# A change to a kernel

A Trainium2 kernel in Tile. Each change is traced through the code before it is run; then its result is given, and at the end why.

## The inputs

From the reference program:

~~~python
D_MODEL = 1024
BATCH = 1
SEQ = 1024
DEPTH = 1
PLE_DIM = 256
HEAD_DIM = 64
DIFF_HEADS = 4
DIFF_QK = 2 * HEAD_DIM
DIFF_V = 2 * HEAD_DIM
DIFF_WIDTH = DIFF_HEADS * DIFF_V
DIL_HEADS = 8
DIL_WIDTH = DIL_HEADS * HEAD_DIM
DIL_PATTERNS = ((128, 1), (512, 4), (2048, 16))
MIX_WIDTH = DIFF_WIDTH + DIL_WIDTH
Q_BLOCK = 128
NORM_EPS = 1e-6
MASK_VALUE = -1e30
IN_SPLIT_SIZES = (
    DIFF_HEADS * DIFF_QK,
    DIFF_HEADS * DIFF_QK,
    DIFF_WIDTH,
    DIL_WIDTH,
    DIL_WIDTH,
    DIL_WIDTH,
    MIX_WIDTH,
)
IN_WIDTH = sum(IN_SPLIT_SIZES)
IN_SPLIT_IDX = tuple(int(v) for v in np.cumsum(IN_SPLIT_SIZES)[:-1])
kernel_name = "hymba_diff_dilated_alibi_ple_encoder"
_drawn_inputs = setup_inputs
def setup_inputs(seed: int = 0) -> dict:
    key = jax.random.key(seed)
    ks = jax.random.split(key, 20)
    f32 = jnp.float32
    def gain(k, n):
        return 1.0 + 0.02 * jax.random.normal(k, (DEPTH, n), f32)
    return {
        "x": jax.random.normal(ks[0], (BATCH, SEQ, D_MODEL), f32),
        "p": jax.random.normal(ks[1], (DEPTH, BATCH, SEQ, PLE_DIM), f32),
        "mix_norm_g": gain(ks[2], D_MODEL),
        "w_in": jax.random.normal(ks[3], (DEPTH, D_MODEL, IN_WIDTH), f32) * D_MODEL ** -0.5,
        "diff_q_norm_g": gain(ks[4], HEAD_DIM),
        "diff_k_norm_g": gain(ks[5], HEAD_DIM),
        "lambda_q1": 0.1 * jax.random.normal(ks[6], (DEPTH, HEAD_DIM), f32),
        "lambda_k1": 0.1 * jax.random.normal(ks[7], (DEPTH, HEAD_DIM), f32),
        "lambda_q2": 0.1 * jax.random.normal(ks[8], (DEPTH, HEAD_DIM), f32),
        "lambda_k2": 0.1 * jax.random.normal(ks[9], (DEPTH, HEAD_DIM), f32),
        "diff_sub_norm_g": gain(ks[10], DIFF_V),
        "dil_q_norm_g": gain(ks[11], HEAD_DIM),
        "dil_k_norm_g": gain(ks[12], HEAD_DIM),
        "w_out": jax.random.normal(ks[13], (DEPTH, MIX_WIDTH, D_MODEL), f32) * MIX_WIDTH ** -0.5,
        "ple_norm_g": gain(ks[14], D_MODEL),
        "w_ple_gate": jax.random.normal(ks[15], (DEPTH, D_MODEL, D_MODEL), f32) * D_MODEL ** -0.5,
        "w_ple_proj": jax.random.normal(ks[16], (DEPTH, PLE_DIM, D_MODEL), f32) * PLE_DIM ** -0.5,
    }
def setup_inputs(seed=0):
    import zlib
    import numpy as np
    out = dict(_drawn_inputs(seed))
    spreads = {}
    factors = {'mix_norm_g': 4.633,
     'diff_q_norm_g': 8.0,
     'diff_k_norm_g': 8.0,
     'lambda_q1': 7.445,
     'lambda_k2': 8.0,
     'diff_sub_norm_g': 24.464,
     'dil_q_norm_g': 8.0,
     'dil_k_norm_g': 8.0,
     'ple_norm_g': 200.0,
     'p': 3.675,
     'w_ple_gate': 5.254,
     'w_ple_proj': 3.681}
    for name, (base, spread) in spreads.items():
        noise = np.random.default_rng([zlib.crc32(name.encode()), seed]).standard_normal(out[name].shape)
        drawn = base * np.exp(spread * noise) if base else spread * noise
        out[name] = __import__('jax').numpy.asarray(drawn.astype(out[name].dtype))
    for name, factor in factors.items():
        out[name] = (out[name] * factor).astype(out[name].dtype)
    return out
~~~

## The kernel

This version passes the check below. Parts that the changes do not touch are left out, as marked.

~~~python
from contextlib import ExitStack
import concourse.bass as bass
import concourse.tile as tile
from concourse import mybir
from concourse.masks import make_identity
from concourse._compat import with_exitstack
F32 = mybir.dt.float32
F32R = mybir.dt.float32r
F16 = mybir.dt.float16
I32 = mybir.dt.int32
AF = mybir.ActivationFunctionType
ALU = mybir.AluOpType
AX = mybir.AxisListType
PSUM = bass.MemoryType.PSUM
DRAM = bass.MemoryType.DRAM
P = 128
S = 1024
D = 1024
NT = 8
EPS = 1e-6
LAM_INIT = 0.2
# ... lines 22 to 37 stand in the diff
@with_exitstack
def tile_hybrid_layer(ctx: ExitStack, tc, xT, w_att, w_z, w_o, w_g, w_p, pT, vec, lamv, tdil, tdiff, outT):
    nc = tc.nc
    V, A, G, T = nc.vector, nc.scalar, nc.gpsimd, nc.tensor
    cst = ctx.enter_context(tc.tile_pool(name="cst", bufs=1, reuse_waits="tile"))
    drm = ctx.enter_context(tc.tile_pool(name="drm", bufs=1, space=DRAM))
    small = ctx.enter_context(tc.tile_pool(name="small", bufs=2, reuse_waits="tile"))
# ... lines 45 to 49 left out
    A.dma_start(vec_sb, vec)
    lam_sb = cst.tile([P, 4, 64], F32, name="lam_sb")
    A.dma_start(lam_sb.rearrange("p a b -> p (a b)"), lamv.broadcast_to([P, 256]))
# ... lines 53 to 60 left out
    V.reduce_sum(lsum, lprod, axis=AX.X)
    A.activation(lsum, lsum, AF.Exp)
# ... lines 63 to 67 left out
        V.tensor_scalar(out=y.bitcast(I32), in0=a.bitcast(I32), scalar1=1, scalar2=None, op0=ALU.arith_shift_right)
        V.tensor_scalar(out=y.bitcast(I32), in0=y.bitcast(I32), scalar1=-1.0, scalar2=float(0x5F3759DF), op0=ALU.mult, op1=ALU.add)
        for _ in range(steps):
# ... lines 71 to 73 left out
    qk_d = {n: drm.tile([2, 4, P, S], F32, name=f"{n}_d") for n in ("bq", "bk", "dq", "dk")}
    bv_d = drm.tile([S, 8, 128], F32, name="bv_d")
    dv_d = drm.tile([S, 4, 256], F32, name="dv_d")
    zs_d = drm.tile([4, P, S], F32, name="zs_d")
    rs_d = drm.tile([NT, P], F32, name="rs_d")
    st_d = drm.tile([4, 8, S], F32, name="st_d")
    f_d = drm.tile([2, 8, S], F32, name="f_d")
    sub_d = drm.tile([4, NT, P], F32, name="sub_d")
    def split(hi, lo, src, engine=None):
        A.copy(hi, src)
        (engine or V).tensor_sub(lo, src, hi.bitcast(F32))
    def pool(name, bufs=1, **kw):
# ... lines 86 to 92 stand in the diff
    def qk_scale(n):
        return {"bq": qgain[:, 0:1], "dq": qgain[:, 1:2], "bk": vec_sb[:, C_BK : C_BK + 1], "dk": vec_sb[:, C_DK : C_DK + 1]}[n]
    def qk_factor(n, ss, g):
        fac = small.tile([P, NT, g], F32, tag="fac", name=f"fac_{n}")
        tmp = small.tile([P, NT, g], F32, tag="factmp", name=f"factmp_{n}")
        ssn = small.tile([P, NT, g], F32, tag="facs", name=f"facs_{n}")
        V.tensor_mul(ssn, ss, r2[:, :, None].broadcast_to([P, NT, g]))
        V.tensor_scalar(out=ssn, in0=ssn, scalar1=1.0 / 64, scalar2=EPS, op0=ALU.mult, op1=ALU.add)
        newton(fac, ssn, tmp)
        V.tensor_mul(fac, fac, rstd[:, :, None].broadcast_to([P, NT, g]))
        return fac
    with ExitStack() as pa:
# ... lines 105 to 110 stand in the diff
            wr = wp.tile([P, 512], F32, tag="wraw", bufs=6, name=f"wr_{c}_{d}")
            nc.sync.dma_start(wr, w_att[d * P : (d + 1) * P, c * 512 : (c + 1) * 512])
            wh = wp.tile([P, 512], F32R, tag="whi", bufs=13, name=f"wh_{c}_{d}")
            wl = wp.tile([P, 512], F32R, tag="wlo", bufs=13, name=f"wl_{c}_{d}")
            split(wh, wl, wr)
            return wh, wl
        def mm3(ps, t, d, w):
            ts_ = slice(t * P, (t + 1) * P)
# ... lines 119 to 121 left out
        def finish_bv(t, ps):
            vt = ap_.tile([P, 8, 2, 64], F32R, tag="vt", bufs=4, name=f"vt_{t}")
            psv = ps.rearrange("p (h w) -> p h w", h=8)
            A.activation(vt[:, :, 0, :], psv, AF.Copy, scale=rstd[:, t : t + 1])
            V.scalar_tensor_tensor(out=vt[:, :, 1, :], in0=psv, scalar=rstd[:, t : t + 1], in1=vt[:, :, 0, :].bitcast(F32), op0=ALU.mult, op1=ALU.subtract)
            nc.sync.dma_start(bv_d[t * P : (t + 1) * P].rearrange("t h w -> t (h w)"), vt.rearrange("p h a w -> p (h a w)").bitcast(F32))
        def qk_raw(c, t, ps, ss):
            raw = ap_.tile([P, 512], F32, tag="raw", bufs=9, name=f"raw_{c}_{t}")
            A.copy(raw, ps)
            sq = ap_.tile([P, 512], F32, tag="sq", bufs=2, name=f"sq_{c}_{t}")
            G.tensor_mul(sq, raw, raw)
            V.reduce_sum(ss[:, t, :], sq.rearrange("p (g w) -> p g w", g=8), axis=AX.X)
            return raw
        def qk_finish(c, raws, ss):
# ... lines 136 to 138 left out
            for half in range(2):
                hi = ap_.tile([P, 4, 512], F32R, tag="qkhi", name=f"hi_{n}_{half}")
                lo = ap_.tile([P, 4, 512], F32R, tag="qklo", name=f"lo_{n}_{half}")
                for tt in range(4):
                    t = 4 * half + tt
                    raw = raws[t]
                    rv = raw.rearrange("p (g w) -> p g w", g=8)
                    G.tensor_mul(rv, rv, fac[:, t, :, None].broadcast_to([P, 8, 64]))
                    tp = ps_t.tile([P, 4, P], F32, tag="t", name=f"tp_{n}_{t}")
                    for f in range(4):
                        T.transpose(tp[:, f, :], raw[:, f * P : (f + 1) * P], ident)
                    ts_ = slice(tt * P, (tt + 1) * P)
                    A.activation(hi[:, :, ts_], tp, AF.Copy, scale=gain)
                    V.scalar_tensor_tensor(out=lo[:, :, ts_], in0=tp, scalar=gain, in1=hi[:, :, ts_].bitcast(F32), op0=ALU.mult, op1=ALU.subtract)
                for s_, tl in enumerate((hi, lo)):
                    nc.sync.dma_start(qk_d[n][s_][:, :, half * 512 : half * 512 + 512].rearrange("f p t -> p f t"), tl.bitcast(F32))
        ps0 = [ps_mm.tile([P, 512], F32, tag="mm", name=f"mm_0_{t}") for t in range(6)]
        w0 = []
        for d in range(8):
            xt = ap_.tile([P, S], F32, tag="vt", bufs=4, name=f"xt_{d}")
            A.dma_start(xt, xT[d * P : (d + 1) * P, :])
            w0.append(w_tiles(0, d))
            g = vec_sb[:, C_G1 + d : C_G1 + d + 1]
            A.activation(h_hi[:, d, :], xt, AF.Copy, scale=g)
            V.scalar_tensor_tensor(out=h_lo[:, d, :], in0=xt, scalar=g, in1=h_hi[:, d, :].bitcast(F32), op0=ALU.mult, op1=ALU.subtract)
            if d == 0:
                A.activation(acc, xt, AF.Square)
            else:
                sqx = ap_.tile([P, S], F32, tag="vt", bufs=4, name=f"sqx_{d}")
                A.activation(sqx, xt, AF.Square)
                G.tensor_add(acc, acc, sqx)
            for t in range(6):
                mm3(ps0[t], t, d, w0[d])
        pst = ps_t.tile([P, 4, P], F32, tag="t", name="tp_ms")
# ... lines 173 to 177 left out
        V.tensor_scalar(out=ms, in0=pstf[:, 0:NT], scalar1=1.0 / D, scalar2=EPS, op0=ALU.mult, op1=ALU.add)
        newton(rstd, ms, mst)
        V.tensor_mul(r2, rstd, rstd)
        pst2 = ps_t.tile([P, 4, P], F32, tag="t", name="tp_rs")
# ... lines 182 to 184 left out
        nc.sync.dma_start(rs_d, rrow)
        w_next = w0
        for c in range(3):
# ... lines 188 to 191 left out
            for t in range(NT):
# ... lines 193 to 200 left out
                else:
                    raws.append(qk_raw(c, t, ps, ss))
                if t == 5 and c < 2:
                    w_next = [w_tiles(c + 1, d) for d in range(8)]
            if c < 2:
# ... lines 206 to 215 stand in the diff
            for c in range(6):
                n, part = ("dq", "dk", "dv")[c // 2], c % 2
                col = 1536 + c * 256
                wt = []
                for b in range(4):
                    wr = wp.tile([P, 2, 256], F32, tag="wraw", bufs=3, name=f"w2r_{c}_{b}")
                    nc.sync.dma_start(wr, w_att[b * 256 : (b + 1) * 256, col : col + 256].rearrange("(a p) n -> p a n", p=P))
                    wh = wp.tile([P, 2, 256], F32R, tag="whi", bufs=6, name=f"w2h_{c}_{b}")
                    wl = wp.tile([P, 2, 256], F32R, tag="wlo", bufs=6, name=f"w2l_{c}_{b}")
                    split(wh, wl, wr)
                    wt.append((wh, wl))
# ... lines 227 to 230 left out
                for tp_ in range(4):
                    ps = ps_m.tile([P, 2, 256], F32, tag="m", name=f"mm2_{c}_{tp_}")
                    for a in range(2):
                        ts_ = slice((2 * tp_ + a) * P, (2 * tp_ + a + 1) * P)
# ... lines 235 to 239 left out
                    if n == "dv":
                        vt = ap_.tile([P, 2, 2, 2, P], F32R, tag="vt", bufs=2, name=f"vt2_{c}_{tp_}")
                        for a in range(2):
                            t = 2 * tp_ + a
                            psv = ps[:, a, :].rearrange("p (h w) -> p h w", h=2)
                            A.activation(vt[:, a, :, 0, :], psv, AF.Copy, scale=rstd[:, t : t + 1])
                            V.scalar_tensor_tensor(out=vt[:, a, :, 1, :], in0=psv, scalar=rstd[:, t : t + 1], in1=vt[:, a, :, 0, :].bitcast(F32), op0=ALU.mult, op1=ALU.subtract)
                        nc.sync.dma_start(dv_d[2 * tp_ * P : (2 * tp_ + 2) * P, 2 * part : 2 * part + 2, :].rearrange("(a p) h w -> p a (h w)", p=P), vt.rearrange("p a h l w -> p a (h l w)").bitcast(F32))
                    else:
                        raw = ap_.tile([P, 2, 256], F32, tag="raw", bufs=5, name=f"raw2_{c}_{tp_}")
                        A.copy(raw, ps)
                        sq = ap_.tile([P, 2, 256], F32, tag="sq", bufs=1, name=f"sq2_{c}_{tp_}")
                        G.tensor_mul(sq, raw, raw)
                        V.reduce_sum(ss[:, 2 * tp_ : 2 * tp_ + 2, :].rearrange("p a g -> p (a g)"), sq.rearrange("p a (g w) -> p (a g) w", g=4), axis=AX.X)
                        raws.append(raw)
                    yield
                if n != "dv":
                    gain = qk_scale(n)
                    fac = qk_factor(f"{n}{part}", ss, 4)
                    if n == "dq":
# ... lines 260 to 262 left out
                    for half in range(2):
                        hi = ap_.tile([P, 2, 512], F32R, tag="qkhi", name=f"hi2_{c}_{half}")
                        lo = ap_.tile([P, 2, 512], F32R, tag="qklo", name=f"lo2_{c}_{half}")
                        for b in range(2):
                            tp_ = 2 * half + b
                            raw = raws[tp_]
                            rv = raw.rearrange("p a (g w) -> p (a g) w", g=4)
                            G.tensor_mul(rv, rv, fac[:, 2 * tp_ : 2 * tp_ + 2, :].rearrange("p a g -> p (a g)")[:, :, None].broadcast_to([P, 8, 64]))
                            tp = ps_t.tile([P, 2, 2, P], F32, tag="t", name=f"tp2_{c}_{tp_}")
                            for f in range(2):
                                for a in range(2):
                                    T.transpose(tp[:, f, a, :], raw[:, a, f * P : (f + 1) * P], ident)
                            tv = tp.rearrange("p f a w -> p f (a w)")
                            ts_ = slice(b * 256, (b + 1) * 256)
                            A.activation(hi[:, :, ts_], tv, AF.Copy, scale=gain)
                            V.scalar_tensor_tensor(out=lo[:, :, ts_], in0=tv, scalar=gain, in1=hi[:, :, ts_].bitcast(F32), op0=ALU.mult, op1=ALU.subtract)
                        for s_, tl in enumerate((hi, lo)):
                            nc.sync.dma_start(qk_d[n][s_][2 * part : 2 * part + 2, :, half * 512 : half * 512 + 512].rearrange("f p t -> p f t"), tl.bitcast(F32))
                    yield
        nt_, ct_ = {}, {}
        def load_head(h):
            ft, rows = h // 2, slice(64 * (h % 2), 64 * (h % 2) + 64)
            qn = bp.tile([P, S], F32R, tag="qn", name=f"qn_{h}")
            kn = bp.tile([P, 2, S + 128], F32R, tag="kn", name=f"kn_{h}")
            nc.sync.dma_start(qn.bitcast(F32), qk_d["bq"][:, ft, rows, :])
            for s_ in range(2):
                nc.sync.dma_start(kn[:, s_, 64 : 64 + S].bitcast(F32), qk_d["bk"][s_, ft, rows, :][None].broadcast_to([2, 64, S]))
            G.memset(kn[:, :, 0:64].bitcast(F32), 0.0)
            G.memset(kn[:, :, S + 64 : S + 128].bitcast(F32), 0.0)
            vn = bp.tile([P, 9, P], F32R, tag="vn", name=f"vn_{h}")
            G.memset(vn[0:64, 0, :].bitcast(F32), 0.0)
            G.memset(vn[64:128, 8, :].bitcast(F32), 0.0)
# ... lines 295 to 301 left out
            G.tensor_copy(qc, qn.bitcast(F32).rearrange("p (j r) -> p r j", r=4))
            for s_ in range(2):
                KCOPY.tensor_copy(kc[:, s_], kn[:, s_, 64 : 64 + S].bitcast(F32).rearrange("p (j r) -> p r j", r=4))
# ... lines 305 to 310 left out
        def soft(ps, tabs, h, kind, idx, name):
            sp = bp.tile([P, 2, 256], F32, tag="sp", bufs=4, name=name)
            for a in range(2):
# ... lines 314 to 316 left out
                A.activation(sp[:, a, :], sp[:, a, :], AF.Exp, bias=nm, scale=-1.0, accum_out=stats[:, 2 * kind + 1, col : col + 1])
            return sp
        def split_pt(ps, nb, name, zero=None):
            ph = bp.tile([P, 4, P], F32R, tag="ph", bufs=3, name=f"ph_{name}")
            pl = bp.tile([P, 4, P], F32R, tag="pl", bufs=3, name=f"pl_{name}")
            if zero is not None:
                G.memset(ph[:, zero, :].bitcast(F32), 0.0)
                G.memset(pl[:, zero, :].bitcast(F32), 0.0)
            split(ph[:, nb, :], pl[:, nb, :], ps[:, nb, :])
            return ph, pl
        def fold(h, ps, cols, dsts, name):
            own = slice(64 * (h % 2), 64 * (h % 2) + 64)
            other = slice(64 - 64 * (h % 2), 128 - 64 * (h % 2))
            tmp = bp.tile([P, 512], F32, tag="fold", bufs=2, name=name)
            A.copy(tmp[own, cols], ps[other, cols])
            for dst, cs in dsts:
                V.tensor_add(dst, ps[own, cs], tmp[own, cs])
        def group1(h):
            qn, kn, vn, tb = nt_[h]
            own = slice(64 * (h % 2), 64 * (h % 2) + 64)
            oo = bp.tile([P, S], F32, tag="os", bufs=2, name=f"oo1_{h}")
            e = {}
            po = None
            for u in range(5):
                if u < 4:
                    ps = ps_s.tile([P, 2, 256], F32, tag="s", name=f"s1_{h}_{u}")
                    for a in range(2):
                        q = 2 * u + a
                        for s_ in range(2):
                            T.matmul(ps[:, a, :], qn[:, q * P : (q + 1) * P], kn[:, s_, q * P : q * P + 256], start=(s_ == 0), stop=(s_ == 1))
                    tabs = [tb[:, o : o + 256] for o in (256 if u == 0 else 0, 512 if u == 3 else 0)]
                    e[u] = soft(ps, tabs, h, 0, 2 * u, f"e1_{h}_{u}")
                pt = ps_t.tile([P, 4, P], F32, tag="t", name=f"t1_{h}_{u}")
                if u > 0:
                    T.transpose(pt[:, 0, :], e[u - 1][:, 1, 128:256], ident)
                if u < 4:
                    T.transpose(pt[:, 1, :], e[u][:, 0, 0:128], ident)
                    T.transpose(pt[:, 2, :], e[u][:, 0, 128:256], ident)
                    T.transpose(pt[:, 3, :], e[u][:, 1, 0:128], ident)
                nb = slice(1, 4) if u == 0 else slice(0, 1) if u == 4 else slice(0, 4)
                ph, pl = split_pt(pt, nb, f"1_{h}_{u}", 0 if u == 0 else 1 if u == 4 else None)
                for a in range(2 if u < 4 else 1):
                    j = 2 * u + a
                    if j % 3 == 0:
                        po = ps_o.tile([P, 512], F32, tag="o", name=f"o1_{h}_{j}")
                    cs = slice((j % 3) * P, (j % 3) * P + 256)
                    for i, part in enumerate((ph, pl)):
                        T.matmul(po[:, cs], vn[:, j, :], part[:, 2 * a : 2 * a + 2, :], start=(j % 3 == 0 and i == 0), stop=(j % 3 == 2 and i == 1), skip_group_check=True)
                    if j == 2:
                        fold(h, po, slice(128, 512), [(oo[own, 0:384], slice(128, 512))], f"f1_{h}_0")
                    elif j == 5:
                        extra = bp.tile([P, 2, P], F32, tag="extra", bufs=1, name=f"extra_{h}")
                        fold(h, po, slice(0, 512), [(oo[own, 384:768], slice(128, 512)), (extra[own, 0, :], slice(0, 128))], f"f1_{h}_1")
                        G.tensor_add(oo[own, 256:384], oo[own, 256:384], extra[own, 0, :])
                    elif j == 8:
                        fold(h, po, slice(0, 384), [(oo[own, 768:1024], slice(128, 384)), (extra[own, 1, :], slice(0, 128))], f"f1_{h}_2")
                        G.tensor_add(oo[own, 640:768], oo[own, 640:768], extra[own, 1, :])
            nc.sync.dma_start(o_d[0, h // 2, own, :], oo[own])
        def group2(h):
            qc, kc, vc, tb = ct_[h]
            own = slice(64 * (h % 2), 64 * (h % 2) + 64)
            oo = bp.tile([P, S], F32, tag="os", bufs=2, name=f"oo2_{h}")
            for r in range(4):
                ps = ps_s.tile([P, 2, 256], F32, tag="s", name=f"s2_{h}_{r}")
                for a in range(2):
                    for s_ in range(2):
                        T.matmul(ps[:, a, :], qc[:, r, a * P : (a + 1) * P], kc[:, s_, r, :], start=(s_ == 0), stop=(s_ == 1))
                e = soft(ps, [tb[:, 896 - a * P : 1152 - a * P] for a in range(2)], h, 1, 2 * r, f"e2_{h}_{r}")
                pt = ps_t.tile([P, 4, P], F32, tag="t", name=f"t2_{h}_{r}")
                for a in range(2):
                    for kt in range(2):
                        T.transpose(pt[:, 2 * kt + a, :], e[:, a, kt * P : (kt + 1) * P], ident)
                ph, pl = split_pt(pt, slice(0, 4), f"2_{h}_{r}")
                if r % 2 == 0:
                    po = ps_o.tile([P, 512], F32, tag="o", name=f"o2_{h}_{r}")
                cs = slice((r % 2) * 256, (r % 2) * 256 + 256)
                n = 0
                for kt in range(2):
                    for part in (ph, pl):
                        T.matmul(po[:, cs], vc[:, r, kt, :], part[:, 2 * kt : 2 * kt + 2, :], start=(n == 0), stop=(n == 3))
                        n += 1
                if r % 2 == 1:
                    fold(h, po, slice(0, 512), [(oo[own, (r - 1) * 256 : (r + 1) * 256], slice(0, 512))], f"f2_{h}_{r}")
# ... lines 400 to 429 stand in the diff
            return f_d[1].rearrange("h t -> (h t)").rearrange("(o r g j) -> o g r j", o=1, r=4, g=8)[:, h, :, half * P : half * P + P].broadcast_to([64, 4, P])
        def y_dil(i, half, zt):
            o = []
            for k in range(2):
                ot = zp.tile([P, 512], F32, tag="od", bufs=2, name=f"od{k}_{i}_{half}")
                fb = zp.tile([P, 512], F32, tag="fb", bufs=1, name=f"fb{k}_{i}_{half}")
# ... lines 436 to 442 left out
                G.tensor_mul(ot, ot, fb)
                o.append(ot)
            ov = o[0].rearrange("p (j r) -> p r j", r=4)
            G.tensor_add(ov, ov, o[1].rearrange("p (r j) -> p r j", r=4))
            G.tensor_mul(o[0], o[0], zt)
# ... lines 448 to 457 stand in the diff
            nxt = weights(Z_ORDER[0])
            yield
            for n, f in enumerate(Z_ORDER):
                hi, lo = nxt
                for h in range(2):
                    ps = ps_z.tile([P, 512], F32, tag="z", name=f"psz_{f}_{h}")
                    hs = slice(h * 512, h * 512 + 512)
                    for d in range(8):
                        T.matmul(ps, hi[:, d, :], h_hi[:, d, hs], start=(d == 0), stop=False)
                        yield
                        T.matmul(ps, hi[:, d, :], h_lo[:, d, hs], start=False, stop=False)
                        yield
                        T.matmul(ps, lo[:, d, :], h_hi[:, d, hs], start=False, stop=(d == 7))
# ... lines 471 to 474 left out
                    zr = zp.tile([P, 512], F32, tag="zr", bufs=1, name=f"zr_{f}_{h}")
                    if ZR_ACT:
                        A.copy(zr, ps)
                        G.tensor_mul(zr, zr, rb[:, hs])
                    else:
                        V.tensor_mul(zr, ps, rb[:, hs])
                    zt = zp.tile([P, 512], F32, tag="zt", bufs=1, name=f"zt_{f}_{h}")
                    A.activation(zt, zr, AF.Tanh, scale=0.5)
                    G.tensor_mul(zt, zt, zr)
                    G.tensor_add(zt, zt, zr)
                    if f < 4:
                        nc.sync.dma_start(zs_d[f, :, hs], zt)
                    else:
                        y_dil(f - 4, h, zt)
                    yield
# ... lines 490 to 496 stand in the diff
                nc.sync.dma_start(st_d[2 * a : 2 * a + 2].rearrange("k h (i p) -> (k h i) p", p=P), row)
            n = {}
            for k in range(4):
                n[k] = small.tile([P, 64], F32, tag=f"mrg{k}", bufs=1, name=f"mrg{k}")
                if k < 2:
# ... lines 502 to 514 left out
            A.activation(w[1], w[1], AF.Exp)
            A.activation(w[2], w[2], AF.Exp)
            V.tensor_mul(w[3], w[1], l1)
            V.tensor_mul(w[0], w[2], l2)
            V.tensor_add(w[3], w[3], w[0])
            V.reciprocal(w[3], w[3])
            f1 = small.tile([P, 64], F32, name="f1")
            f2 = small.tile([P, 64], F32, name="f2")
            V.scalar_tensor_tensor(out=nat(f1), in0=w[1], scalar=0.5, in1=w[3], op0=ALU.mult, op1=ALU.mult)
# ... lines 524 to 546 stand in the diff
        def z_part(n):
            for _ in range(n):
# ... lines 549 to 555 stand in the diff
        def scores(g, c):
            if not 0 <= g < 32:
                return
            hd, i = divmod(g, 8)
            maps, _, l0, _, _ = head(hd)
            qs, ks = maps[c]
            sp = bp.tile([P, S], F32, tag="ed", bufs=ED_BUFS, name=f"ed_{hd}_{i}_{c}")
            nm = small.tile([P, 2], F32, tag=f"nm{c}", name=f"nm_{hd}_{i}_{c}")
            for half in range(2):
                ps = ps_s.tile([P, 512], F32, tag="s", name=f"sd_{hd}_{i}_{c}_{half}")
                hs = slice(half * 512, half * 512 + 512)
                for s_ in range(2):
                    T.matmul(ps, qs[:, i * P : (i + 1) * P], ks[:, s_, hs], start=(s_ == 0), stop=(s_ == 1))
                off = (7 - i) * P + half * 512
                V.tensor_tensor_reduce(out=sp[:, hs], in0=ps, in1=td[:, off : off + 512], scale=4.0 ** -(hd + 1), scalar=BIG if half == 0 else nm[:, 0:1], op0=ALU.add, op1=ALU.min, accum_out=nm[:, half : half + 1])
            l = l0[:, i : i + 1] if c == 0 else small.tile([P, 1], F32, tag="dl1", name=f"l1_{hd}_{i}")
            A.activation(sp, sp, AF.Exp, bias=nm[:, 1:2], scale=-1.0, accum_out=l)
# ... lines 573 to 581 left out
        def turn(g, b):
            if not 0 <= g < 32:
                return
            k, qo = g // 2, slice((g % 2) * P, (g % 2) * P + P)
# ... lines 586 to 588 left out
            pt = ps_t.tile([P, 4, P], F32, tag="t", name=f"td_{g}_{b}")
            for j in range(4):
                T.transpose(pt[:, j, :], es[g, 0][0][:, (4 * b + j) * P : (4 * b + j + 1) * P], ident)
            split(ph[k, b][:, :, qo], pl[k, b][:, :, qo], pt)
        pos = {}
        def values(k, b):
# ... lines 595 to 597 left out
            vd = heads[hd][1][b]
# ... lines 599 to 601 left out
            for j in range(4):
                T.matmul(po, vd[:, j, 0, :], ph[k, b][:, j, :], start=(b == 0 and j == 0), stop=False)
                T.matmul(po, vd[:, j, 0, :], pl[k, b][:, j, :], start=False, stop=False)
                T.matmul(po, vd[:, j, 1, :], ph[k, b][:, j, :], start=False, stop=(b == 1 and j == 3))
            if b == 1:
                asb = bp.tile([P, 256], F32, tag="asb", bufs=2, name=f"asb_{k}")
                A.copy(asb, po)
                nc.sync.dma_start(a_d[hd, :, i * P : (i + 2) * P], asb)
                sq = bp.tile([P, 256], F32, tag="sqd", bufs=1, name=f"sqd_{k}")
                A.activation(sq, po, AF.Square)
                pos[k] = sq
        def sums(k):
            if not 0 <= k < 16:
# ... lines 615 to 621 stand in the diff
        facs = {}
        def factors(hd):
            _, _, l0, ssq, sub = heads[hd]
            V.tensor_mul(l0, l0, l0)
            V.tensor_scalar_mul(l0, l0, EPS)
            V.scalar_tensor_tensor(out=sub, in0=ssq, scalar=1.0 / 128, in1=l0, op0=ALU.mult, op1=ALU.add)
            fac = small.tile([P, 8], F32, tag="dfac", name=f"dfac_{hd}")
            tmp = small.tile([P, 8], F32, tag="dtmp", name=f"dtmp_{hd}")
            newton(fac, sub, tmp)
# ... lines 631 to 637 stand in the diff
            nc.sync.dma_start(sub_d[hd], row)
        def step(g):
            k = g // 2
            if g % 8 == 3 and g // 8 < 3:
                head(g // 8 + 1)
            scores(g + 1, 0)
            z_part(ZP[0])
            if g % 2 == 0:
                sums(k - 2)
# ... lines 647 to 656 stand in the diff
            turn(g, 0)
            turn(g, 1)
            if g in MERGE_AT:
                next(merge, None)
# ... lines 661 to 689 stand in the diff
                return t
            for i in range(4):
                split(y_hi[4 + i], y_lo[4 + i], load(f"av_d{i}", yd_d[i], 2), YD_ENG[i] == "G" and G)
            for hd in range(4):
                av = load(f"av{hd}", a_d[hd], 2)
                fb = load(f"fb{hd}", sub_d[hd : hd + 1].rearrange("o a b -> o (a b)").broadcast_to([P, S]), 1)
                eng = G if hd < YG else V
                if hd < YG:
                    G.tensor_scalar_mul(av, av, vec_sb[:, C_SUB : C_SUB + 1])
                    G.tensor_mul(av, av, fb)
                else:
# ... lines 701 to 728 stand in the diff
        acc = xp.tile([P, S], F32, name="acc2")
        def weights(src, f, nm):
            raw = wp.tile([P, 8, P], F32, tag="cw", bufs=2, name=f"cw_{nm}_{f}")
            nc.sync.dma_start(raw, src[f])
            hi = wp.tile([P, 8, P], F32R, tag="cwh", name=f"cwh_{nm}_{f}")
            lo = wp.tile([P, 8, P], F32R, tag="cwl", name=f"cwl_{nm}_{f}")
            split(hi, lo, raw)
            return hi, lo
        order = [4, 5, 6, 7, 0, 1, 2, 3]
        for f in range(8):
            hi, lo = weights(w_o, f, "o")
            for half in range(2):
                hs = slice(half * 512, half * 512 + 512)
                ps = ps_c.tile([P, 512], F32, tag="c", name=f"pso_{f}_{half}")
                for n, d in enumerate(order):
                    T.matmul(ps, hi[:, d, :], y_hi[d][:, hs], start=(n == 0), stop=False)
                    T.matmul(ps, hi[:, d, :], y_lo[d][:, hs], start=False, stop=False)
                    T.matmul(ps, lo[:, d, :], y_hi[d][:, hs], start=False, stop=(n == 7))
                xin = ep.tile([P, 512], F32, tag="xin", bufs=3, name=f"xin_{f}_{half}")
                A.dma_start(xin, xT[f * P : (f + 1) * P, hs])
                x1 = ep.tile([P, 512], F32, tag="x1", bufs=3, name=f"x1_{f}_{half}")
                V.tensor_add(x1, ps, xin)
                nc.sync.dma_start(x1_d[f, :, hs], x1)
                g = vec_sb[:, C_G2 + f : C_G2 + f + 1]
                A.activation(h2h[f][:, hs], x1, AF.Copy, scale=g)
                V.scalar_tensor_tensor(out=h2l[f][:, hs], in0=x1, scalar=g, in1=h2h[f][:, hs].bitcast(F32), op0=ALU.mult, op1=ALU.subtract)
                if f == 0:
                    A.activation(acc[:, hs], x1, AF.Square)
                else:
                    sq = ep.tile([P, 512], F32, tag="sq2", name=f"sq2_{f}_{half}")
                    A.activation(sq, x1, AF.Square)
                    G.tensor_add(acc[:, hs], acc[:, hs], sq)
# ... lines 761 to 766 left out
        V.tensor_scalar(out=ms, in0=pm, scalar1=1.0 / D, scalar2=EPS, op0=ALU.mult, op1=ALU.add)
        newton(rs2, ms, mst)
        pt = ps_m.tile([NT, P], F32, tag="m", name="pm3")
        T.transpose(pt, rs2, ident)
        row = small.tile([P, P], F32, tag="row", name="rrow2")[0:NT, :]
        V.tensor_copy(row, pt)
# ... lines 773 to 779 stand in the diff
                hs = slice(half * 512, half * 512 + 512)
                pl = ep.tile([P, 512], F32, tag="pl", name=f"pl_{f}_{half}")
                A.dma_start(pl, pl_d[f, :, hs])
                ps = ps_c.tile([P, 512], F32, tag="c", name=f"psg_{f}_{half}")
                for d in range(8):
                    T.matmul(ps, hi[:, d, :], h2h[d][:, hs], start=(d == 0), stop=False)
                    T.matmul(ps, hi[:, d, :], h2l[d][:, hs], start=False, stop=False)
                    T.matmul(ps, lo[:, d, :], h2h[d][:, hs], start=False, stop=(d == 7))
                x1 = ep.tile([P, 512], F32, tag="x1", bufs=3, name=f"x1b_{f}_{half}")
                A.dma_start(x1, x1_d[f, :, hs])
                gt = ep.tile([P, 512], F32, tag="gt", name=f"gt_{f}_{half}")
                V.tensor_mul(gt, ps, rb2[:, hs])
                A.activation(gt, gt, AF.Tanh, scale=0.5)
                V.scalar_tensor_tensor(out=gt, in0=gt, scalar=1.0, in1=pl, op0=ALU.add, op1=ALU.mult)
                G.tensor_add(gt, gt, x1)
                nc.sync.dma_start(outT[f * P : (f + 1) * P, hs], gt)
def _tables():
# ... lines 797 to 811 left out
    tdiff = np.abs(pi - y + 896).astype(np.float16)
    return tdil, tdiff
def _arrange(inputs):
# ... lines 815 to 827 left out
    tdil, tdiff = _tables()
    return {
# ... lines 830 to 834 left out
        "w_p": blocks(a["w_ple_proj"][0]),
        "pT": a["p"][0, 0].T,
# ... lines 837 to 839 left out
        "tdiff": tdiff,
    }
def kernel(**inputs):
# ... lines 843 to 849 left out
    for name, a in _arrange(inputs).items():
        a = _np.ascontiguousarray(a)
        arrays[f"in_{name}_dram"] = a
        args.append(nc.dram_tensor(f"in_{name}_dram", a.shape, _mybir.dt.from_np(a.dtype), kind="ExternalInput").ap())
    args.append(nc.dram_tensor("out_0_dram", (D, S), _mybir.dt.float32, kind="ExternalOutput").ap())
# ... lines 855 to 858 left out
~~~

## The check

Each version is built for the chip and then run in the instruction-level simulator with its race detector on. The run must end, and the outputs must be finite and agree with the reference within bounds. A version can fail by a data race, a semaphore race, a deadlock, NaN or inf, wrong values, a read of memory that it has not written, or a refusal by the build. The simulator fills memory that was never written with NaN and refuses most reads of bytes that still belong to an earlier tile. Tile gives a tile its slot at its first write; tiles of one tag take their slots in the order in which the code first writes them, while other ready work may be reordered; a deadlock over slots is found when the kernel is built.

## Change 1, to the kernel above

~~~diff
--- before.py
+++ after.py
@@ -22,16 +22,20 @@
 BIG = 3.0e38
 POOL_TILES = ()
 Z_RATE = 0.8
+PLE_ENG = "V"
 ED_BUFS = 5
+P_RATE = 2.2
+PLE_FIRST = True
+P_LATE = 150
 ZP = (4, 4, 4)
-Z_PRO = 12
+Z_PRO = 20
 Z_ORDER = (0, 4, 5, 6, 7, 1, 2, 3)
 MANUAL = {mybir.EngineType.PE}
 ZR_ACT = True
 Z_LATE = 0
 ROW_AT = 4
 YD_ENG = "GGGG"
-YG = 2
+YG = 0
 MERGE_AT = (0, 3)
 C_G1, C_G2, C_BQ, C_BK, C_DQ, C_DK, C_SUB = 0, 8, 16, 17, 18, 19, 20
 NVEC = 21
@@ -86,7 +90,6 @@
         return tc.tile_pool(name=name, bufs=bufs, reuse_waits="tile", **kw)
     stats = cst.tile([P, 4, 64], F32, name="stats")
     st_h = ExitStack()
-    ps_t = st_h.enter_context(pool("ps_t", 2, space=PSUM))
     hpool = st_h.enter_context(pool("hpool"))
     h_hi = hpool.tile([P, 8, S], F32R, name="h_hi")
     h_lo = hpool.tile([P, 8, S], F32R, name="h_lo")
@@ -105,6 +108,7 @@
         wp = pa.enter_context(pool("wp"))
         ap_ = pa.enter_context(pool("ap_"))
         ps_mm = pa.enter_context(pool("ps_mm", 6, space=PSUM))
+        ps_t = pa.enter_context(pool("ps_t1", 2, space=PSUM))
         acc = wp.tile([P, S], F32, name="acc")
         CH = ["bq", "bk", "bv"]
         def w_tiles(c, d):
@@ -206,10 +210,11 @@
                 qk_finish(c, raws, ss)
     o_d = drm.tile([2, 4, P, S], F32, name="o_d")
     with ExitStack() as pb:
+        ap_ = pb.enter_context(pool("ap2"))
         wp = pb.enter_context(pool("w2"))
-        ap_ = pb.enter_context(pool("ap2"))
         bp = pb.enter_context(pool("bp", side="right"))
         ps_m = pb.enter_context(pool("ps_m", 2, space=PSUM))
+        ps_t = pb.enter_context(pool("ps_t2", 2, space=PSUM))
         ps_s = pb.enter_context(pool("ps_s", 2, space=PSUM))
         ps_o = pb.enter_context(pool("ps_o", 2, space=PSUM))
         def proj():
@@ -400,30 +405,51 @@
             nc.sync.dma_start(o_d[1, h // 2, own, :], oo[own])
         fill = proj()
         def filler(k=1):
-            for _ in range(k):
-                next(fill, None)
+            with tc.high_priority(offset=-P_LATE):
+                for _ in range(k):
+                    next(fill, None)
         filler(1)
+        due = 0.0
         for h in range(8):
             load_head(h)
-            group1(h)
-            filler(2)
-            group2(h)
-            filler(2)
+            for group in (group1, group2):
+                group(h)
+                due += P_RATE
+                filler(int(due))
+                due -= int(due)
         for _ in fill:
             pass
     a_d = drm.tile([4, P, S], F32, name="a_d")
     yd_d = drm.tile([4, P, S], F32, name="yd_d")
     pl_d = drm.tile([8, P, S], F32, name="pl_d")
     with ExitStack() as pb:
+        zw = pb.enter_context(pool("zw"))
+        lp = pb.enter_context(pool("lp"))
         zp = pb.enter_context(pool("zp", 2))
-        lp = pb.enter_context(pool("lp"))
         bp = pb.enter_context(pool("cp", side="right"))
-        ps_z = pb.enter_context(pool("ps_z", 1, space=PSUM))
+        ps_z = pb.enter_context(pool("ps_z", 2, space=PSUM))
+        ps_t = pb.enter_context(pool("ps_t3", 2, space=PSUM))
         ps_s = pb.enter_context(pool("ps_s3", 3, space=PSUM))
         ps_o = pb.enter_context(pool("ps_o3", 1, space=PSUM))
-        ps_x = pb.enter_context(pool("ps_x", 1, space=PSUM))
+        td = lp.tile([P, 1920], F16, tag="td", bufs=1, name="td")
+        nc.sync.dma_start(td, tdiff)
+        def load_map(hd, c):
+            rows = slice(64 * c, 64 * c + 64)
+            qs = lp.tile([P, S], F32R, tag="qs", bufs=3, name=f"qs_{hd}_{c}")
+            ks = lp.tile([P, 2, S], F32R, tag="ks", bufs=3, name=f"ks_{hd}_{c}")
+            nc.sync.dma_start(qs.bitcast(F32), qk_d["dq"][:, hd, rows, :])
+            for s_ in range(2):
+                nc.sync.dma_start(ks[:, s_, :].bitcast(F32), qk_d["dk"][s_, hd, rows, :][None].broadcast_to([2, 64, S]))
+            return qs, ks
+        def load_diff(hd):
+            maps = [load_map(hd, 0)]
+            maps.append(load_map(hd, 1))
+            vd = [lp.tile([P, 4, 2, P], F32R, tag="vd", bufs=3, name=f"vd_{hd}_{b}") for b in range(2)]
+            for b in range(2):
+                nc.sync.dma_start(vd[b].rearrange("p j a w -> p j (a w)").bitcast(F32), dv_d[b * 512 : (b + 1) * 512, hd, :].rearrange("(j p) w -> p j w", p=P))
+            return maps, vd
+        loads = {0: load_diff(0)}
         rb = zp.tile([P, S], F32, tag="rb", bufs=1, name="rb")
-        nc.sync.dma_start(rb, rs_d.rearrange("(o a) b -> o (a b)", o=1).broadcast_to([P, S]))
         def f_row(k, h, half):
             if k == 0:
                 return f_d[0, h : h + 1, half * 512 : half * 512 + 512].broadcast_to([64, 512])
@@ -448,10 +474,10 @@
             nc.sync.dma_start(yd_d[i, :, half * 512 : half * 512 + 512], o[0])
         def zpath():
             def weights(f):
-                raw = zp.tile([P, 8, P], F32, tag="zraw", bufs=1, name=f"zraw_{f}")
+                raw = zw.tile([P, 8, P], F32, tag="zraw", bufs=1, name=f"zraw_{f}")
                 A.dma_start(raw, w_z[f])
-                hi = zp.tile([P, 8, P], F32R, tag="zhi", name=f"zhi_{f}")
-                lo = zp.tile([P, 8, P], F32R, tag="zlo", name=f"zlo_{f}")
+                hi = zw.tile([P, 8, P], F32R, tag="zhi", bufs=2, name=f"zhi_{f}")
+                lo = zw.tile([P, 8, P], F32R, tag="zlo", bufs=2, name=f"zlo_{f}")
                 A.copy(hi, raw)
                 G.tensor_sub(lo, raw, hi.bitcast(F32))
                 return hi, lo
@@ -490,7 +516,7 @@
         def merge_dil():
             sv = stats.rearrange("p a c -> p (a c)")
             for a in range(2):
-                pt = ps_x.tile([P, P], F32, tag="x", name=f"pstat_{a}")
+                pt = ps_s.tile([P, P], F32, tag="s", name=f"pstat_{a}")
                 T.transpose(pt, sv[:, a * P : (a + 1) * P], ident)
                 row = small.tile([P, P], F32, tag="row", name=f"srow_{a}")
                 V.tensor_copy(row, pt)
@@ -524,23 +550,6 @@
             V.scalar_tensor_tensor(out=cls(f2), in0=w[2], scalar=0.5, in1=w[3], op0=ALU.mult, op1=ALU.mult)
             nc.sync.dma_start(f_d[0].rearrange("h (c x) -> (h c) x", x=64), f1)
             nc.sync.dma_start(f_d[1].rearrange("h t -> (h t)").rearrange("(r q j) -> q r j", r=4, j=16), f2.rearrange("p (r j) -> p r j", r=4))
-        td = lp.tile([P, 1920], F16, tag="td", bufs=1, name="td")
-        nc.sync.dma_start(td, tdiff)
-        def load_map(hd, c):
-            rows = slice(64 * c, 64 * c + 64)
-            qs = lp.tile([P, S], F32R, tag="qs", bufs=3, name=f"qs_{hd}_{c}")
-            ks = lp.tile([P, 2, S], F32R, tag="ks", bufs=3, name=f"ks_{hd}_{c}")
-            nc.sync.dma_start(qs.bitcast(F32), qk_d["dq"][:, hd, rows, :])
-            for s_ in range(2):
-                nc.sync.dma_start(ks[:, s_, :].bitcast(F32), qk_d["dk"][s_, hd, rows, :][None].broadcast_to([2, 64, S]))
-            return qs, ks
-        def load_diff(hd):
-            maps = [load_map(hd, 0)]
-            maps.append(load_map(hd, 1))
-            vd = [lp.tile([P, 4, 2, P], F32R, tag="vd", bufs=3, name=f"vd_{hd}_{b}") for b in range(2)]
-            for b in range(2):
-                nc.sync.dma_start(vd[b].rearrange("p j a w -> p j (a w)").bitcast(F32), dv_d[b * 512 : (b + 1) * 512, hd, :].rearrange("(j p) w -> p j w", p=P))
-            return maps, vd
         zgen = zpath()
         merge = merge_dil()
         heads, es, ph, pl = {}, {}, {}, {}
@@ -549,7 +558,7 @@
                 next(zgen, None)
         def head(hd):
             if hd not in heads:
-                maps, vd = load_diff(hd)
+                maps, vd = loads.pop(hd, None) or load_diff(hd)
                 l0, ssq, sub = (small.tile([P, 8], F32, tag=f"d{n}", name=f"{n}_{hd}") for n in ("l0", "ssq", "sub"))
                 heads[hd] = maps, vd, l0, ssq, sub
             return heads[hd]
@@ -615,7 +624,7 @@
                 return
             hd, i = divmod(2 * k, 8)
             ssq = heads[hd][3]
-            pss = ps_x.tile([P, 2], F32, tag="x", name=f"pss_{k}")
+            pss = ps_s.tile([P, 2], F32, tag="s", name=f"pss_{k}")
             for a in range(2):
                 T.matmul(pss[:, a : a + 1], pos[k][:, a * P : (a + 1) * P], ones, start=True, stop=True)
             V.tensor_copy(ssq[:, i : i + 2], pss)
@@ -631,7 +640,7 @@
             V.tensor_scalar_mul(fac, fac, 0.5 * (1.0 - LAM_INIT))
             facs[hd] = fac
         def row_out(hd):
-            pt = ps_x.tile([8, P], F32, tag="x", name=f"pfac_{hd}")
+            pt = ps_s.tile([8, P], F32, tag="s", name=f"pfac_{hd}")
             T.transpose(pt, facs[hd], ident)
             row = small.tile([P, P], F32, tag="row", name=f"frow_{hd}")[0:NT, :]
             V.tensor_copy(row, pt)
@@ -647,10 +656,10 @@
                 values(k - 1, 0)
                 if g >= 10 and (g - 10) % 8 == 0:
                     factors((g - 10) // 8)
+                if g >= 12 and (g - 12) % 8 == 0:
+                    row_out((g - 12) // 8)
             else:
                 values(k - 1, 1)
-                if g >= 11 and (g - 11) % 8 == 0:
-                    row_out((g - 11) // 8)
             combine(g)
             scores(g + 1, 1)
             z_part(ZP[1])
@@ -661,29 +670,51 @@
             z_part(ZP[2])
         with tc.manual_schedule(engines=MANUAL):
             next(zgen)
-            head(0)
+            nc.sync.dma_start(rb, rs_d.rearrange("(o a) b -> o (a b)", o=1).broadcast_to([P, S]))
             z_part(Z_PRO)
             scores(0, 0)
             scores(0, 1)
-            for g in range(36):
+            for g in range(37):
                 step(g)
             z_part(1000)
     st_h.close()
     x1_d = drm.tile([8, P, S], F32, name="x1_d")
     r2_d = drm.tile([NT, P], F32, name="r2_d")
     with ExitStack() as pc:
-        wp = pc.enter_context(pool("wcp", 2))
-        yf_pool = pc.enter_context(pool("yfp", side="right"))
+        yp = pc.enter_context(pool("yp"))
+        wp = pc.enter_context(pool("wcp", 2, side="right"))
+        ep = pc.enter_context(pool("ep", 2, side="right"))
+        ps_p = pc.enter_context(pool("ps_p", 1, space=PSUM))
         ps_c = pc.enter_context(pool("ps_c", 6, space=PSUM))
-        ps_p = pc.enter_context(pool("ps_p", 1, space=PSUM))
         ps_m = pc.enter_context(pool("ps_m4", 1, space=PSUM))
-        py = ExitStack()
-        yd_pool = py.enter_context(pool("ydp"))
-        y_hi = [(yf_pool if f < 4 else yd_pool).tile([P, S], F32R, name=f"y_hi{f}") for f in range(8)]
-        y_lo = [(yf_pool if f < 4 else yd_pool).tile([P, S], F32R, name=f"y_lo{f}") for f in range(8)]
+        y_hi, y_lo = {}, {}
+        for f in (4, 5, 6, 7, 0, 1, 2, 3):
+            y_hi[f] = yp.tile([P, S], F32R, name=f"y_hi{f}")
+            y_lo[f] = yp.tile([P, S], F32R, name=f"y_lo{f}")
         with ExitStack() as ys:
             pp = ys.enter_context(pool("pp"))
             sp = ys.enter_context(pool("ysp"))
+            for half in range(2):
+                hs = slice(half * 512, half * 512 + 512)
+                pr = pp.tile([P, 2, 512], F32, tag="pr", name=f"pr{half}")
+                p_hi = pp.tile([P, 2, 512], F32R, tag="p_hi", name=f"p_hi{half}")
+                p_lo = pp.tile([P, 2, 512], F32R, tag="p_lo", name=f"p_lo{half}")
+                A.dma_start(pr, pT[:, hs].rearrange("(a p) t -> p a t", p=P))
+                split(p_hi, p_lo, pr, PLE_ENG == "G" and G)
+                for f in range(8):
+                    wr = pp.tile([P, 2, P], F32, tag="wpr", bufs=2, name=f"wpr_{f}_{half}")
+                    A.dma_start(wr, w_p[f])
+                    whi = pp.tile([P, 2, P], F32R, tag="wph", bufs=2, name=f"wph_{f}_{half}")
+                    wlo = pp.tile([P, 2, P], F32R, tag="wpl", bufs=2, name=f"wpl_{f}_{half}")
+                    split(whi, wlo, wr, PLE_ENG == "G" and G)
+                    ps = ps_p.tile([P, 512], F32, tag="p", name=f"psp_{f}_{half}")
+                    for d in range(2):
+                        T.matmul(ps, whi[:, d, :], p_hi[:, d, :], start=(d == 0), stop=False)
+                        T.matmul(ps, whi[:, d, :], p_lo[:, d, :], start=False, stop=False)
+                        T.matmul(ps, wlo[:, d, :], p_hi[:, d, :], start=False, stop=(d == 1))
+                    o = pp.tile([P, 512], F32, tag="plo", bufs=2, name=f"plo_{f}_{half}")
+                    A.mul(o, ps, 0.5)
+                    nc.sync.dma_start(pl_d[f, :, hs], o)
             def load(nm, src, bufs):
                 t = sp.tile([P, S], F32, tag=nm[:2], bufs=bufs, name=nm)
                 nc.sync.dma_start(t, src)
@@ -701,28 +732,6 @@
                     V.scalar_tensor_tensor(out=av, in0=av, scalar=vec_sb[:, C_SUB : C_SUB + 1], in1=fb, op0=ALU.mult, op1=ALU.mult)
                 eng.tensor_mul(av, av, load(f"zs{hd}", zs_d[hd], 2))
                 split(y_hi[hd], y_lo[hd], av, eng)
-            for half in range(2):
-                hs = slice(half * 512, half * 512 + 512)
-                pr = pp.tile([P, 2, 512], F32, tag="pr", name=f"pr{half}")
-                p_hi = pp.tile([P, 2, 512], F32R, tag="p_hi", name=f"p_hi{half}")
-                p_lo = pp.tile([P, 2, 512], F32R, tag="p_lo", name=f"p_lo{half}")
-                A.dma_start(pr, pT[:, hs].rearrange("(a p) t -> p a t", p=P))
-                split(p_hi, p_lo, pr, G)
-                for f in range(8):
-                    wr = pp.tile([P, 2, P], F32, tag="wpr", bufs=2, name=f"wpr_{f}_{half}")
-                    A.dma_start(wr, w_p[f])
-                    whi = pp.tile([P, 2, P], F32R, tag="wph", bufs=2, name=f"wph_{f}_{half}")
-                    wlo = pp.tile([P, 2, P], F32R, tag="wpl", bufs=2, name=f"wpl_{f}_{half}")
-                    split(whi, wlo, wr, G)
-                    ps = ps_p.tile([P, 512], F32, tag="p", name=f"psp_{f}_{half}")
-                    for d in range(2):
-                        T.matmul(ps, whi[:, d, :], p_hi[:, d, :], start=(d == 0), stop=False)
-                        T.matmul(ps, whi[:, d, :], p_lo[:, d, :], start=False, stop=False)
-                        T.matmul(ps, wlo[:, d, :], p_hi[:, d, :], start=False, stop=(d == 1))
-                    o = pp.tile([P, 512], F32, tag="plo", bufs=2, name=f"plo_{f}_{half}")
-                    A.mul(o, ps, 0.5)
-                    nc.sync.dma_start(pl_d[f, :, hs], o)
-        ep = pc.enter_context(pool("ep", 2, side="right"))
         xp = pc.enter_context(pool("x1p", side="right"))
         h2h = [xp.tile([P, S], F32R, name=f"h2h{f}") for f in range(8)]
         h2l = [xp.tile([P, S], F32R, name=f"h2l{f}") for f in range(8)]
@@ -773,7 +782,6 @@
         nc.sync.dma_start(r2_d, row)
         rb2 = xp.tile([P, S], F32, name="rb2")
         nc.sync.dma_start(rb2, r2_d.rearrange("(o a) b -> o (a b)", o=1).broadcast_to([P, S]))
-        py.close()
         for f in range(8):
             hi, lo = weights(w_g, f, "g")
             for half in range(2):
~~~

### Trace

1. The hunks in order.
   - Constants: new `PLE_ENG`, `P_RATE`, `PLE_FIRST`, `P_LATE`; `Z_PRO` 12 to 20, `YG` 2 to 0.
   - `ps_t` leaves `st_h` and becomes three pools, `ps_t1`, `ps_t2`, `ps_t3`, one per phase.
   - `ap2` and `w2` swap opening order.
   - The filler runs under a lowered priority, at 2.2 per group.
   - Third phase: new `zw` pool, `ps_z` 1 to 2, `ps_x` gone. `td` and `load_diff(0)` move earlier and the `rb` load moves later.
   - `pstat`, `pss` and `pfac` move to `ps_s` tag "s".
   - `row_out` moves from odd steps (11, ...) to even steps (12, ...), and the loop runs 37 steps.
   - Last phase: one `yp` pool for y; `wcp` and `ep` on the right; the PLE block goes first, on V; `py` is gone.

2. PSUM banks: does any phase exceed eight? Phase one: `ps_mm` 6 + `ps_t1` 2 = 8. Phase two: 2+2+2+2 = 8. Phase three: `ps_z` 2 + `ps_t3` 2 + `ps_s3` 3 + `ps_o3` 1 = 8. Last: 1+6+1 = 8. The Trainium skill's PSUM page gives 8 banks of 2 KiB. The old `ps_t` closed with `st_h` before the last phase, and the printed transposes there use `ps_m`. Exactly full each time.

3. Is `ps_t` bound whenever a helper uses it? `qk_finish`, `proj`, `group1`, `group2` and `turn` read the enclosing name when called. `qk_finish` and `tp_ms` run inside `pa`; `proj` is drained by `for _ in fill: pass` inside the second block; `turn` runs inside the third. Each call therefore meets the pool that is open.

4. Filler. Printed yields: four `c` of q/k with 4+1 and two of dv with 4, so 28. The first call takes one. `due` goes 2.2, 4.4-2, ..., so trips run 2, 2, 2, 2, 3; sixteen groups give 35 in all, enough, and the drain loop follows anyway. Could a lowered priority lock the "t" slots, two of them shared by `t1_`, `t2_` and `tp2_`? First writes keep code order within the tag, and each `tp2_` is read by `A.activation` and `V.scalar_tensor_tensor` traced before the next tile. The earliest unfinished instruction in code order waits only on earlier tiles whose readers are also earlier. No cycle forms.

5. Tag "s" now mixes score tiles with small ones in three slots. In an even step g, from 4 on, the order is `scores(g+1,0)` (two tiles), then `pss`, perhaps `pfac`, then `scores(g+1,1)`; an odd step has no `pss` or `pfac`. `pss` is released by `V.tensor_copy(ssq...)`, `pfac` and `pstat` by `V.tensor_copy(row, pt)`, score tiles by `V.tensor_tensor_reduce`; all are traced right after their writes. Do those V reads wait on later PE work? The reduce needs an "ed" slot: at `scores(g+1,0)` live tiles are g's two plus the new one, within five, and older ones were last read by `combine(g-1)` and `turn(g-1, ...)`. Closed. In `pss`, two matmuls start at columns 0 and 1 of one bank; the second `start=True` clears bits, not data, by the skill's PSUM page, and nothing accumulates after it.

6. Row timing. `sums(k-2)` at g=10 is `sums(3)`, the last pair of head 0; `factors(0)` follows it in the same branch; `row_out(0)` comes at 12. Middle: factors at 18, row at 20. Last: `sums(15)` and `factors(3)` at 34, `row_out(3)` at 36, which `range(37)` includes. So all four rows of `sub_d` are written. Step 36 also calls `scores(37,0)` and `turn(36, ...)`, which return by their guards, and `sums(16)`, guarded by `0 <= k < 16`. `values(17,0)` and `combine(36)` have guards on left-out lines; the earlier loop called `values(16, ...)` and `combine(35)`, already past their ends, so a range test there covers the new arguments.

7. `Z_PRO` is 20: can `y_dil` read `f_d` before the merge writes it? The merge ends with `next(merge)` in step 3, before that step's `ZP[2]`. Advances by then: 20 + 3*12 + 8 = 64, against 56 before. `y_dil(0, 0)` is reached in the third half-tile (f=0 twice, then f=4, h=0). Printed yields are two per d plus one closing, 17; lines 471-474 are left out. With 17 the read would fall at advance 51, already too early for the earlier count of 56. A yield per matmul gives 25, so the read falls at 75, past 64. The counts 19 to 21 that would separate the versions do not match a regular yield per matmul. The order holds on that reading, with some residue from the unseen lines.

8. `rb`: who writes it before use? `next(zgen)` only runs `weights(0)`, then yields. The DMA into `rb` follows, before `z_part(Z_PRO)`, and the first `rb[:, hs]` read comes after 24 matmuls. `rs_d` was written in phase one.

9. `loads = {0: load_diff(0)}` reads `qk_d["dq"]`, `qk_d["dk"]` and `dv_d`, all written by `proj`, drained above it. `head(0)`, now first called from `scores(0, 0)`, pops the pair. `qs`, `ks` and `vd` keep three slots, and `load_diff` order is heads 0, 1, 2, 3 as before. `td` is written before any score.

10. Last phase, operands and order. `PLE_ENG == "G" and G` gives False, so `engine or V` picks V for SBUF subtractions, legal there. `pl_d` is stored before the gate loop loads it. With `YG` 0, all four heads take `V.scalar_tensor_tensor` with a [P,1] scalar, then V multiply and split. `y_hi` is a dict with keys 0 to 7, all filled before `w_o`.

11. Space. While `ys` is open: `yp` 64 KiB, `wcp` 24, `ep` 24, `pp` 22, `ysp` 20 = 154 KiB. Afterwards: 64+24+24 plus `xp` (64 + `acc` 4 + `rb2` 4) = 184 KiB, with constants of a few KiB, under the 208 of the skill's SBUF page. The old code also held all of y until after `rb2`, so the removed `py.close()` does not raise the peak. Right-side pools open `wcp`, `ep`, `xp` in stack order, and `pp` and `ysp` close above `yp`. `zw` only takes 20 KiB out of `zp`.

12. Weighing. The riskiest new access is `y_dil`'s read of `f_d` after `Z_PRO` grew, closed, on step 7's reading of the left-out lines, by 64 advances against 75; next is the sharing of "s", closed by V copies traced right behind each write. Smaller residues are the left-out guards and how the builder takes a negative priority offset. No fault was found, so the forecast is a pass.

Verdict before the run: it passes the check (chance of passing: 85 in 100).

### Result

The version passed the check.

## Why change 1 passed

A near version was refused by the build:

~~~text
ValueError: Not enough space for pool "pp" with 22 kb per partition, max_allocated=0 in MemoryType.SB. There was 13.6875 kb per partition left
  Pool allocated at kernel.py:696
  line 864, in kernel: tile_hybrid_layer(tc, *args)
~~~

From that version to this one:

~~~diff
--- before.py
+++ after.py
@@ -685,5 +685,4 @@
         wp = pc.enter_context(pool("wcp", 2, side="right"))
         ep = pc.enter_context(pool("ep", 2, side="right"))
-        xp = pc.enter_context(pool("x1p", side="right"))
         ps_p = pc.enter_context(pool("ps_p", 1, space=PSUM))
         ps_c = pc.enter_context(pool("ps_c", 6, space=PSUM))
@@ -734,4 +733,5 @@
                 eng.tensor_mul(av, av, load(f"zs{hd}", zs_d[hd], 2))
                 split(y_hi[hd], y_lo[hd], av, eng)
+        xp = pc.enter_context(pool("x1p", side="right"))
         h2h = [xp.tile([P, S], F32R, name=f"h2h{f}") for f in range(8)]
         h2l = [xp.tile([P, S], F32R, name=f"h2l{f}") for f in range(8)]
~~~

The version fits because the gate-phase pool opens late. `xp = pc.enter_context(pool("x1p", side="right"))` stands after the `with ExitStack() as ys:` block, so `pp` and `ysp` have closed before the 72 KiB of `x1p` are taken (`h2h` 32, `h2l` 32, `acc2` 4, `rb2` 4).

While `ys` is open, the pools of this phase hold `yp` 64, `wcp` 24, `ep` 24, `pp` 22 and `ysp` 20: 154 KiB. Afterwards they hold 64+24+24+72 = 184 KiB.

The near version opened `x1p` right after `ep`. Its 184 KiB were then taken before `pp` asked for 22 KiB, and the message reports 13.6875 left. `ysp` would have needed 20 more, 226 KiB in all. With the 208 KiB of the Trainium skill's SBUF page, the message leaves 208-184-13.6875 = 10.3125 KiB for the pools opened earlier. On that figure the last phase of this version peaks at 194.3125 KiB and fits.

The rule is that pools open at once must fit together in a partition. The refusal comes from the message; the sizes come from the code.

On a chip. No chip run of this version is shown, and a pass in the simulator leaves that open.

The trace in hindsight. The forecast was right. Step 11 decided it: its two sums, 154 and 184 KiB, hold because `x1p` does not overlap `pp` and `ysp`; the near version overlaps them, which makes 226. One figure there is too low: "constants of a few KiB" is 10.3125 KiB by the near message with a 208 KiB limit, so the peak of this phase is about 194.3 KiB, still inside.

Step 12 ranked the `f_d` read as the riskiest access and did not name the place where `x1p` opens. Step 7 rested on left-out lines, guessing a yield per matmul (25 a half-tile, read at 75 against 64). Step 6 inferred the unseen guards of `values` and `combine`. The pass settles both doubts for the simulator, and the negative priority offset too.

To carry over. When pools are re-sided or opened in another place, list which are open together at each opening and add them in bytes; here a 72 KiB pool fits only after the two scratch pools close.
